# A change to a kernel

A Trainium2 kernel in raw Bass. Each change is traced through the code before it is run; then its result is given, and at the end why.

## The inputs

From the reference program:

~~~python
D_MODEL = 1024
BATCH = 1
SEQ = 2048
DEPTH = 1
DEC_BATCH = 8
DEC_SEQ = 4
PAST_LEN = 2048
PAGE_SIZE = 128
HEAD_DIM = 64
ATT_WIDTH = D_MODEL // 2
ATT_HEADS = ATT_WIDTH // HEAD_DIM
SSM_WIDTH = D_MODEL - ATT_WIDTH
SSM_CH = 16
SSM_GROUPS = SSM_WIDTH // SSM_CH
SSM_STATE = 64
DILATIONS = ((128, 1), (512, 4), (2048, 16))
MAX_SPAN = max(w for w, _ in DILATIONS)
Q_BLOCK = 128
FFN_HIDDEN = -(-8 * D_MODEL // (3 * 256)) * 256
N_MOD = 6
EPS = 1e-6
kernel_name = 'hymba_s5_longnet_decode_step'
~~~

The reference program's inputs, by name, type and shape:

~~~text
x_prompt: float32 [1, 2048, 1024]
x_sample: float32 [8, 4, 1024]
cache_k: float32 [1, 8, 2048, 8, 64]
cache_v: float32 [1, 8, 2048, 8, 64]
state_ssm_re: float32 [1, 8, 32, 64]
state_ssm_im: float32 [1, 8, 32, 64]
c_prompt: float32 [1, 1024]
c_sample: float32 [8, 1024]
norm1_g: float32 [1, 1024]
norm2_g: float32 [1, 1024]
w_ada: float32 [1, 1024, 6144]
b_ada: float32 [1, 6144]
w_in: float32 [1, 1024, 2048]
q_gain: float32 [1, 64]
k_gain: float32 [1, 64]
ssm_a_re: float32 [1, 32, 64]
ssm_a_im: float32 [1, 32, 64]
ssm_log_dt: float32 [1, 32]
ssm_b_re: float32 [1, 32, 64, 16]
ssm_b_im: float32 [1, 32, 64, 16]
ssm_c_re: float32 [1, 32, 16, 64]
ssm_c_im: float32 [1, 32, 16, 64]
ssm_d: float32 [1, 512]
w_glu: float32 [1, 512, 512]
attn_out_g: float32 [1, 512]
ssm_out_g: float32 [1, 512]
w_out: float32 [1, 1024, 1024]
w_gate: float32 [1, 1024, 2816]
w_up: float32 [1, 1024, 2816]
w_down: float32 [1, 2816, 1024]
~~~

## The kernel

This version passes the check below. Parts that the changes do not touch are left out, as marked.

~~~python
import concourse.bass as bass
from concourse import mybir
from contextlib import ExitStack
import math
F32 = mybir.dt.float32
F32R = mybir.dt.float32r
ALU = mybir.AluOpType
ACT = mybir.ActivationFunctionType
AX = mybir.AxisListType
D = 1024
SEQ = 2048
NB, TS = 8, 4
NS = NB * TS
# ... lines 14 to 19 left out
FF = 2816
# ... lines 21 to 23 left out
class Steps:
    def __init__(self, eng, sem, base=0):
        self.eng, self.sem, self.base, self.n = eng, sem, base, 0
# ... lines 27 to 29 left out
    def wait(self):
        self.eng.wait_ge(self.sem, self.base + self.n)
# ... lines 32 to 34 left out
class Pool_:
# ... lines 36 to 38 left out
    def sb(self, name, shape, dt=F32):
        return self.ctx.enter_context(self.nc.sbuf_tensor(name + self.suffix, shape, dt))
    def ps(self, name, shape):
        return self.ctx.enter_context(self.nc.psum_tensor(name + self.suffix, shape, F32))
    def sem(self, name):
        handle = self.ctx.enter_context(self.nc.semaphore(name + self.suffix))
        self.nums.append(handle.num)
        return handle
# ... lines 47 to 62 left out
    def __init__(self, add, i=None, mult=0):
        self.add, self.i, self.mult = add, i, mult
# ... lines 65 to 90 left out
def wait(eng, sem, value):
    if not isinstance(value, int) or value > 0:
        eng.wait_ge(sem, value)
# ... lines 94 to 113 left out
def attention_stage(nc, t, const):
# ... lines 115 to 167 left out
    with ExitStack() as ctx:
        P = Pool_(nc, ctx)
# ... lines 170 to 188 left out
        (turned, out_act, out_dve, scored, masked, exped, valued, oT_sb, oT_back, o_sb) = (
            P.sem("a_" + x) for x in ("turned", "outa", "outd", "sc", "mk", "ex", "pv", "ots", "otb", "ob"))
        block = ctx.enter_context(nc.Block())
        def wait_turned(eng, u):
            eng.wait_ge(turned, turn_index[u] + 1)
        def wait_out(eng, u):
            eng.wait_ge((out_dve, out_act)[by_act(u)], out_count[u])
        def turn_bank(u):
            return t_ps[turn_index[u] % 2]
        def turned_out(eng, move, u):
            wait_turned(eng, u)
# ... lines 200 to 206 left out
            else:
                i, x = u
                if i >= 2:
                    eng.wait_ge(valued, i - 1)
# ... lines 211 to 247 left out
        def _(pe):
            ident = const["ident"]
# ... lines 250 to 253 left out
            def turn_rows(u):
# ... lines 255 to 260 left out
                mm.then_inc(turned, 1)
# ... lines 262 to 276 left out
            def probs(i):
                n, quad = divmod(i, 2)
                pe.wait_ge(exped, i + 1)
                for u in units(i):
# ... lines 281 to 285 left out
                    mm.then_inc(turned, 1)
# ... lines 287 to 326 left out
        def _(act):
# ... lines 328 to 337 left out
            def oT_out(n):
# ... lines 339 to 341 left out
                act.activation(oT[:, n % 2].rearrange("p j n -> p (j n)"), o_ps[n % 2][:, :], ACT.Copy).then_inc(oT_sb, 1)
# ... lines 343 to 405 left out
def front_stage(nc, t, const, keep):
# ... lines 407 to 422 left out
    with ExitStack() as ctx:
        P = Pool_(nc, ctx)
# ... lines 425 to 465 left out
        ident, eps, sgn, nsgn = (const[v] for v in ("ident", "eps", "sgn", "nsgn"))
# ... lines 467 to 487 left out
        def load_mod_bias(eng, r):
            for c in range(4):
                n = r * W2 + c * 512
                eng.dma_start(mod[32 * c:32 * c + NC, :], b_ada_v[:, n:n + 512].broadcast_to([NC, 512])).then_inc(d_ba if r else d_ba0, 16)
        def store_mod(eng, r):
            for c in range(4):
                n = r * W2 + c * 512
                eng.dma_start(t["mod"][:, n:n + 512], mod[32 * c:32 * c + NC, :]).then_inc(d_mst, 16)
        def load_octet(eng, o):
            gs = slice(o * OCT, (o + 1) * OCT)
            for dst, (top, bottom) in ((bA, ("ssm_b_re", "ssm_b_im")), (bJ, ("ssm_b_im", "ssm_b_re"))):
                for part, name in enumerate((top, bottom)):
                    eng.dma_start(dst[part * ST:(part + 1) * ST], t[name][gs].rearrange("g n c -> n g c")).then_inc(d_oct, 16)
            for j, name in enumerate(("ssm_c_re", "ssm_c_im", "ssm_c_im", "ssm_c_re")):
                eng.dma_start(cin[:, j, :], t[name][gs].rearrange("g c n -> (g c) n")).then_inc(d_oct, 16)
        @block.sync
        def _(sp):
# ... lines 505 to 524 left out
            for n in range(T):
# ... lines 526 to 556 left out
                if n == LAST - 2:
# ... lines 558 to 560 left out
                    sp.dma_start(h[0:NS, :], t["norm1_g"].rearrange("(o n) -> o n", o=1).broadcast_to([NS, D])).then_inc(d_sg, 16)
# ... lines 562 to 584 left out
        def _(act):
# ... lines 586 to 614 left out
            def turned(n):
# ... lines 616 to 621 left out
                act.activation(hT[:, n % 2, 0, :, 0:r], hT_ps[:, :].rearrange("p (k n) -> p k n", n=128)[:, :, 0:r], ACT.Copy).then_inc(hT_hi, 1)
            def rounded(k):
                act.wait_ge(d_win[k], 16)
                act.wait_ge(s_mm, 1)
                act.activation(w[1][k][:, :], w_raw[0][k][:, :], ACT.Copy).then_inc(w_hi, 1)
            norm(0)
            act.wait_ge(spread, 1)
            act.activation(B[:, :], out_ps[:, 0:D], ACT.Copy).then_inc(s_B, 1)
# ... lines 630 to 639 left out
            for n in range(T):
# ... lines 641 to 651 left out
                if 1 <= n <= UNITS:
                    act.wait_ge(s_wt, n)
                    act.wait_ge(d_zw, 16 * (n - 1))
                    act.activation(wT[:, :, :, :].rearrange("p a g c -> p (a g c)"), psY[:, :], ACT.Copy).then_inc(s_wTo, 1)
# ... lines 656 to 658 left out
                act.activation(vu[0:r, 0:AW], out_ps[0:r, D:D + AW], ACT.Copy).then_inc(v_out, 1)
# ... lines 660 to 662 left out
                act.activation(vu[0:r, AW:D], out_ps[0:r, D + AW:2 * D], ACT.Copy).then_inc(u_out, 1)
        @block.tensor
        def _(pe):
# ... lines 666 to 715 left out
            def product(n, c, k):
# ... lines 717 to 722 left out
            def turn_w(u):
# ... lines 724 to 730 left out
                for a, v in enumerate((wA, wJ)):
                    for g in range(UG):
                        mm = pe.transpose(psY[:, (a * UG + g) * 128:(a * UG + g + 1) * 128], v[:, g].rearrange("p s c -> p (s c)"), ident[:, :])
# ... lines 734 to 755 left out
            for k in range(KT):
                pe.wait_ge(w_lo, k + 1)
                for c in range(4):
                    product(0, c, k)
                if k == 5:
                    turn(1)
            for n in range(1, T):
                pe.wait_ge(hT_lo, n + 1)
                for c in range(4):
                    pe.wait_ge((qk_normed, qk_normed, v_out, u_out)[c], n)
                    for k in range(KT):
                        product(n, c, k)
                    between(n, c)
        @block.vector
        def _(dve):
# ... lines 771 to 843 left out
            def ahead(n):
# ... lines 845 to 859 left out
            def octet(o, ps):
# ... lines 861 to 878 left out
                dve.tensor_scalar(cA[:, :, :].rearrange("p g c -> p (g c)"), ps[:, 0:128], sgn[:, :], None, ALU.mult)
                dve.tensor_scalar(cJ[:, :, :].rearrange("p g c -> p (g c)"), ps[:, 128:256], -1.0, None, ALU.mult).then_inc(s_small, 1)
                dve.wait_ge(s_small, o + 1)
            def unit(u):
# ... lines 883 to 908 left out
            def toeplitz_out(u):
# ... lines 910 to 914 left out
                for g in range(UG):
                    last = dve.scalar_tensor_tensor(m_sb[:, j + g, 0:CH], ident[0:CH, 0:CH], dT[:, u * UG + g:u * UG + g + 1],
# ... lines 917 to 925 left out
            ahead(0)
# ... lines 927 to 930 left out
            ahead(1)
            for k in range(6, KT):
                rest(k)
            for n in range(T):
# ... lines 935 to 937 left out
                if n + 1 == LAST:
                    dve.wait_ge(d_sA, 32)
                    dve.wait_ge(d_sg, 16)
                    dve.scalar_tensor_tensor(A[0:NS, :], A[0:NS, :], 1.0, h[0:NS, :], ALU.add, ALU.mult).then_inc(scaled, 1)
                    dve.wait_ge(scaled, 2)
                if 1 < n + 1 < T:
                    ahead(n + 1)
                dve.wait_ge(qk_sq, n + 1)
                dve.tensor_reduce(hss[0:r, 0, :], qk[0:r, :].rearrange("p (a d) -> p a d", d=HD), AX.X, ALU.add).then_inc(qk_ss, 1)
# ... lines 947 to 958 left out
                if n < UNITS:
                    unit(n)
# ... lines 961 to 1042 left out
def state_space_stage(nc, t, const, keep):
    UT = 4
    AHEAD_T, AHEAD_V = 3, 2
    WIDE = NCH + NB
    with ExitStack() as ctx:
        P = Pool_(nc, ctx)
# ... lines 1049 to 1067 left out
        ps_t = [P.ps(f"y_ps_t{x}", [128, 512]) for x in range(2)]
        ps_v = [[P.ps(f"y_ps_v{x}{a}", [128, 512]) for a in range(2)] for x in range(2)]
        ps_y = [P.ps(f"y_ps_y{x}", [128, 512]) for x in range(2)]
        d_w, d_t, d_m = (P.sem2("y_" + x) for x in ("dw", "dt", "dm"))
        d_u = [P.sem(f"y_du{x}") for x in range(BLKS)]
        (d_us, d_h, d_y, d_f, zeroed, grouped, trp, uTs, v_ps, gmul, gsub, hl_made, scanned, turned, fin_made, yp, ya, hinp, h0s, h0t, has, hlp, finp, tails) = (
# ... lines 1074 to 1084 left out
        def tables(g):
            b, j = divmod(g, GB)
            return zc[:, b % 2, Z_T:Z_COLS].rearrange("p (a g k) -> p a g k", a=2, g=GB)[:, :, j, :]
        def part(g, at):
            b, j = divmod(g, GB)
            return zc[:, b % 2, at + j * 128:at + (j + 1) * 128]
        @block.sync
        def _(sp):
# ... lines 1093 to 1095 left out
            def load_zc(b):
                for c0, c1, sem in ((Z_W, Z_M, d_w), (Z_T, Z_COLS, d_t), (Z_M, Z_T, d_m)):
                    sp.dma_start(zc[:, b % 2, c0:c1], t["zc"][b, :, c0:c1]).then_inc(sem[b % 2], 16)
# ... lines 1099 to 1125 left out
        def _(pool):
            pool.memset(uSg[:, :, 0:TS, :], 0.0)
            pool.memset(H[:, :, :, 0:1], 0.0).then_inc(zeroed, 1)
            for g in range(GROUPS):
# ... lines 1130 to 1136 left out
                pool.tensor_tensor(H[:, q, 1, 1:], tabs[:, 1, :], G[:, q, :], ALU.mult).then_inc(turned, 1)
# ... lines 1138 to 1140 left out
        def _(act):
            def turned_in(g):
# ... lines 1143 to 1145 left out
                act.activation(uT[:, g % UT, :], ps_t[g % 2][:, 0:WIDE], ACT.Copy).then_inc(uTs, 1)
            def group(b):
# ... lines 1148 to 1150 left out
                if b == 0:
                    act.wait_ge(d_us, 16)
                    act.activation(uSg[:, :, TS:, :].rearrange("p g s c -> p s g c"), uS[:, :, :].rearrange("p s (g c) -> p s g c", g=GROUPS), ACT.Copy)
                for h in range(HALF):
                    last = act.activation(ug[:, b % 2, h].rearrange("p g s c -> p s g c"), u[:, b % 2, h].rearrange("p s (g c) -> p s g c", g=GB), ACT.Copy)
# ... lines 1156 to 1159 left out
            for g in range(GROUPS):
# ... lines 1161 to 1165 left out
                ps = ps_y[g % 2]
                act.activation(y[:, :, :, channels(g)], ps[:, 0:256].rearrange("p (h s c) -> p h s c", h=HALF, s=LC), ACT.Gelu_apprx_tanh)
                act.activation(yS[:, :, channels(g)], ps[0:NB, 256:256 + TS * CH].rearrange("p (s c) -> p s c", s=TS),
                               ACT.Gelu_apprx_tanh).then_inc(ya, 1)
        @block.tensor
        def _(pe):
            ident = const["ident"]
            def transposes(g):
# ... lines 1174 to 1179 left out
                for h in range(HALF):
                    pe.transpose(bank[:, h * 128:(h + 1) * 128], ug[:, g // GB % 2, h, g % GB].rearrange("p s c -> p (s c)"), ident[:, :])
                pe.transpose(bank[:, NCH:WIDE], uSg[:, g].rearrange("p s c -> p (s c)"), ident[0:NB, 0:NB]).then_inc(trp, 1)
# ... lines 1183 to 1192 left out
            def outputs(g):
                ps, r = ps_y[g % 2], g % UT
# ... lines 1195 to 1201 left out
                pe.matmul(ps[0:NB, 256:256 + TS * CH], uT[:, r, NCH:WIDE], m[:, TS * CH:], start=True, stop=False)
                pe.matmul(ps[0:NB, 256:256 + TS * CH], h0[:, 0, g, :], c[:, 0:TS * CH], start=False, stop=True)
                pe.wait_ge(turned, g + 1)
                for h in range(HALF):
                    o, at = ps[:, h * 128:(h + 1) * 128], slice(h * 128, (h + 1) * 128)
# ... lines 1207 to 1210 left out
            for g in range(AHEAD_T):
                transposes(g)
                if g == 0:
                    pe.wait_ge(d_h, 64)
                    for a in range(2):
                        for r in range(2):
                            mm = pe.transpose(ps_y[0][:, a * 256 + r * 128:a * 256 + (r + 1) * 128],
                                              hin[:, r, 2 * a:2 * a + 2, :].rearrange("p a n -> p (a n)"), ident[:, :])
# ... lines 1219 to 1221 left out
            for g in range(GROUPS):
# ... lines 1223 to 1226 left out
                if g == GROUPS - 1:
                    pe.wait_ge(uTs, GROUPS)
                    pe.wait_ge(hl_made, GROUPS)
                    for r in range(2):
                        mm = pe.transpose(ps_t[0][:, r * 128:(r + 1) * 128], hl[:, r * 4:(r + 1) * 4, :].rearrange("p b g -> p (b g)"), ident[:, :])
# ... lines 1232 to 1234 left out
            pe.matmul(ps_t[1][0:GROUPS, 0:128], fin[:, 0, :], ident[:, :], start=True, stop=False)
# ... lines 1236 to 1273 left out
    name, new, dst, dstn, sem = (("cache_k", "k_new", "kt", "kn", "d_k"), ("cache_v", "v_new", "vt", "vn", "d_v"))[which]
    slot = slots[n % S_RING]
    dst, dstn, sem, seq = slot[dst], slot[dstn], slot[sem], t[name][n]
# ... lines 1277 to 1281 left out
def sample_attention_stage(nc, t, const):
# ... lines 1283 to 1289 left out
    with ExitStack() as ctx:
        P = Pool_(nc, ctx)
        slots = const["sample"] + sample_slots(nc, P, range(S_HELD, S_RING))
        kt, vt, kn, vn, d_k, d_v = ([slot[x] for slot in slots] for x in ("kt", "vt", "kn", "vn", "d_k", "d_v"))
        qs = P.sb("b_q", [NS, AW])
# ... lines 1295 to 1303 left out
        ps_t = [P.ps(f"b_ps_t{x}", [128, 512]) for x in range(3)]
        ps_s = [P.ps(f"b_ps_s{x}", [128, 512]) for x in range(3)]
        ps_p = P.ps("b_ps_p", [128, 512])
        ps_o = P.ps("b_ps_o", [128, 512])
# ... lines 1308 to 1312 left out
        def turned_out(eng, i):
            n, g = divmod(i, GT)
            if g in BY_ACT:
                eng.wait_ge(kTa, n * len(BY_ACT) + BY_ACT.index(g) + 1)
            else:
                eng.wait_ge(kTd, n * len(BY_DVE) + BY_DVE.index(g) + 1)
# ... lines 1319 to 1366 left out
        def _(pe):
            ident = const["ident"]
            rows8 = ident[:, :].rearrange("p (j i) -> p j i", i=32)[:, :, 0:ROWS8]
            def transposes(n):
                p = n % S_RING
                pe.wait_ge(d_k[p], 64 * (n // S_RING + 1))
                for g in range(GT):
# ... lines 1374 to 1378 left out
                    for j in range(PAIRS):
                        cols = slice(j * 128, (j + 1) * 128)
                        if g < S_TILES:
                            mm = pe.transpose(ps_t[i % 3][:, cols], kt[p][:, g, cols], ident[:, :])
                        else:
                            mm = pe.transpose(ps_t[i % 3][:, j * S_NEW:(j + 1) * S_NEW], kn[p][:, cols], ident[0:S_NEW, 0:S_NEW])
                    mm.then_inc(kTp, 1)
            def scores(n):
# ... lines 1387 to 1390 left out
                for b, (c0, c1) in enumerate(BANKS):
                    for j in range(PAIRS):
                        mm = pe.matmul(ps_s[b][32 * j:32 * j + 32, 0:c1 - c0], qz[:, n, j, :], kT[:, j, c0:c1], start=True, stop=True)
# ... lines 1394 to 1417 left out
            for j in range(PAIRS):
                mm = pe.transpose(ps_t[0][:, j * NS:(j + 1) * NS], qs[:, j * 128:(j + 1) * 128], ident[0:NS, 0:NS])
# ... lines 1420 to 1430 left out
        def _(act):
            def keys_out(n, gs):
                for g in gs:
# ... lines 1434 to 1437 left out
                    act.activation(keys_dst(g), keys_src(i), ACT.Copy).then_inc(kTa, 1)
            keys_out(0, BY_ACT)
            for n in range(NB):
# ... lines 1441 to 1450 left out
                act.activation(outs[:, n, :], ps_o[:, 0:128], ACT.Copy, scale=rden[:, :]).then_inc(omd, 1)
        @block.vector
        def _(dve):
# ... lines 1454 to 1462 left out
            for e in range(2):
                half = slice(e * HD, (e + 1) * HD)
                last = dve.tensor_copy(qz[half, :, :, e:ROWS8:2].rearrange("p n j t -> p j n t"),
                                       ps_t[0][half, 0:PAIRS * NS].rearrange("p (j n t) -> p j n t", j=PAIRS, n=NB))
# ... lines 1467 to 1469 left out
            for n in range(NB):
# ... lines 1471 to 1475 left out
                for b, (c0, c1) in enumerate(BANKS):
                    mx = dve.tensor_tensor_reduce(pr[:, c0:c1], ps_s[b][:, 0:c1 - c0], mask[:, c0:c1], 1.0, -3e38, ALU.add, ALU.max,
# ... lines 1478 to 1480 left out
                dve.tensor_reduce(top[:, :], tops[:, :], AX.X, ALU.max).then_inc(s_top, 1)
# ... lines 1482 to 1494 left out
RAW_C = 4
def mix_stage(nc, t, const):
    TILES = SEQ // 128 + 1
    LAST = TILES - 1
# ... lines 1499 to 1501 left out
    with ExitStack() as ctx:
        P = Pool_(nc, ctx)
        w_out = P.sb("c_wout", [128, 2, KT, D], F32R)
        w_glu = P.sb("c_wglu", [128, 2, KS, SW], F32R)
        raw = P.sb("c_raw", [128, RAW_C, D])
# ... lines 1507 to 1526 left out
        ps_yT = P.ps("c_ps_yT", [128, 512])
        ps_glu = P.ps("c_ps_glu", [128, 512])
        ps_mT = P.ps("c_ps_mT", [128, D])
        ps_w = P.ps("c_ps_w", [128, D])
        ps_h = P.ps("c_ps_h", [128, D])
        d_raw = [P.sem(f"c_draw{i}") for i in range(RAW_C)]
        d_gain, d_mod = P.sem("c_dgain"), P.sem("c_dmod")
        d_ot, d_x, d_1, d_h = P.sem2("c_dot"), P.sem2("c_dx"), P.sem2("c_d1"), const["h2_stored"]
# ... lines 1535 to 1540 left out
        def rows(n):
            return NS if n == LAST else 128
# ... lines 1543 to 1548 left out
        def piece(i):
            return raw[:, i % RAW_C, :]
# ... lines 1551 to 1555 left out
        def _(sp):
            def load_piece(i):
                if i >= RAW_C:
                    sp.wait_ge(w_lo, i - RAW_C + 1)
                if i < G_PIECES:
                    sp.dma_start(piece(i).rearrange("p (k n) -> p k n", k=2),
                                 t["w_glu"].rearrange("(k p) n -> p k n", p=128)[:, 2 * i:2 * i + 2, :]).then_inc(d_raw[i % RAW_C], 16)
                else:
                    k = i - G_PIECES
                    sp.dma_start(piece(i), t["w_out"][k * 128:(k + 1) * 128, :]).then_inc(d_raw[i % RAW_C], 16)
            def load_y(n):
                sp.dma_start(y[0:rows(n), n % 4, :], t["y"][at(n), :]).then_inc(d_y[n % 4], 16)
            def load_ot(n):
                if n == LAST:
                    sp.dma_start(ot[0:NS, n % 2, 0, 0:AW], t["att_new"]).then_inc(d_ot[n % 2], 16)
# ... lines 1571 to 1590 left out
            for which, dst in ((2, gate1), (4, A2), (3, B2)):
                load_modulation(sp, t, dst[:, 0], which, d_mod, False)
                load_modulation(sp, t, dst[0:NS, 1], which, d_mod, True)
# ... lines 1594 to 1597 left out
            for n in range(TILES):
                if n + 4 < TILES:
                    sp.wait_ge(ymd, n + 1)
                    load_y(n + 4)
                if n + 3 < TILES:
# ... lines 1603 to 1606 left out
                if 1 <= n and n + 1 < TILES:
# ... lines 1608 to 1611 left out
            for p in range(2):
                sp.wait_ge(d_1[p], 16 * ((TILES + 1 - p) // 2))
        @block.gpsimd
        def _(pool):
            for n in range(TILES):
# ... lines 1617 to 1619 left out
            for p in range(2):
                pool.wait_ge(d_h[p], 16 * ((TILES + 1 - p) // 2))
        @block.tensor
        def _(pe):
            ident = const["ident"]
            def turn_y(n):
# ... lines 1626 to 1629 left out
                for k in range(KS):
                    mm = pe.transpose(ps_yT[:, k * 128:k * 128 + r], y[0:r, n % 4, k * 128:(k + 1) * 128], ident[0:r, 0:r])
# ... lines 1632 to 1643 left out
            def turn_m(n):
# ... lines 1645 to 1648 left out
                for k in range(KT):
                    mm = pe.transpose(ps_mT[:, k * 128:k * 128 + r], m[0:r, k * 128:(k + 1) * 128], ident[0:r, 0:r])
# ... lines 1651 to 1667 left out
            def turn_h(n):
# ... lines 1669 to 1672 left out
                for k in range(KT):
                    mm = pe.transpose(ps_h[:, k * 128:k * 128 + r], h2[0:r, n % 2, k * 128:(k + 1) * 128], ident[0:r, 0:r])
                mm.then_inc(h_turned, 1)
            for n in range(-3, TILES + 1):
                for f, i in ((project, n), (turn_h, n - 1), (turn_m, n + 1), (gates, n + 2), (turn_y, n + 3)):
                    if 0 <= i < TILES:
                        f(i)
        @block.scalar
        def _(act):
            def weights(i):
                act.wait_ge(d_raw[i % RAW_C], 16 * (i // RAW_C + 1))
                if i < G_PIECES:
                    act.activation(piece_dst(i, 0), piece(i), ACT.Copy).then_inc(w_hi, 1)
                else:
# ... lines 1687 to 1689 left out
                    act.activation(piece_dst(i, 0), piece(i), ACT.Copy, scale=gain[:, k:k + 1]).then_inc(w_hi, 1)
            def y_out(n):
# ... lines 1692 to 1695 left out
                act.activation(yT[:, 0, :, 0:r], by_k(ps_yT, r), ACT.Copy).then_inc(yT_hi, 1)
# ... lines 1697 to 1718 left out
            def part_roots(n):
                r = rows(n)
                act.wait_ge(squares, 2 * n + 2)
                act.activation(ss[0:r, n % 2, 1, 0:2], ss[0:r, n % 2, 0, 0:2], ACT.Sqrt, scale=1.0 / AW, bias=const["eps"][0:r, :]).then_inc(roots, 1)
            def x1_roots(n):
                r = rows(n)
                act.wait_ge(x1_square, n + 1)
                act.activation(ss[0:r, n % 2, 1, 2:3], ss[0:r, n % 2, 0, 2:3], ACT.Sqrt, scale=1.0 / D, bias=const["eps"][0:r, :]).then_inc(x1_root, 1)
            def merge(n):
# ... lines 1728 to 1731 left out
                act.activation(m[0:r, 0:AW], oa[0:r, n % 2, :], ACT.Copy, scale=ss[0:r, n % 2, 2, 0:1]).then_inc(md, 1)
                act.activation(m[0:r, AW:], ym[0:r, :], ACT.Copy, scale=ss[0:r, n % 2, 2, 1:2]).then_inc(md, 1)
            def h_out(n):
# ... lines 1735 to 1738 left out
                act.activation(h2T[:, n % 2, 0, :, 0:r], by_k(ps_h, r), ACT.Copy).then_inc(hT_hi, 1)
            def m_out(n):
# ... lines 1741 to 1744 left out
                act.activation(mT[:, 0, :, 0:r], by_k(ps_mT, r), ACT.Copy).then_inc(mT_hi, 1)
            for i in range(G_PIECES):
                weights(i)
            for n in range(-3, TILES + 1):
                for f, i in ((gate_of, n + 1), (weigh, n + 2), (x1_squares, n - 1), (part_squares, n + 1), (x1_roots, n - 1), (part_roots, n + 1),
                             (merge, n + 1), (h_out, n - 1), (m_out, n + 1), (y_out, n + 3)):
                    if 0 <= i < TILES:
# ... lines 1752 to 1759 left out
        def _(dve):
# ... lines 1761 to 1780 left out
            def combine(n):
                if n >= 2:
                    dve.wait_ge(md, 2 * n - 2)
                if n == LAST:
                    dve.tensor_copy(oa[0:NS, n % 2, :], ot[0:NS, n % 2, 0, 0:AW]).then_inc(merged, 1)
# ... lines 1786 to 1843 left out
            for n in range(-3, TILES + 1):
                for f, i in ((gated, n + 1), (combine, n + 2), (x1_inverse, n - 1), (part_inverse, n + 1), (normed, n - 1), (residual, n), (h_rest, n - 1),
                             (m_rest, n + 1), (y_rest, n + 3), (gaps, n + 3)):
                    if n == 0 and f is residual:
                        dve.wait_ge(d_mod, 16 * 7)
                        for j, r in ((0, 128), (1, NS)):
# ... lines 1850 to 1852 left out
                    if 0 <= i < TILES:
# ... lines 1854 to 1859 left out
                        weights(i)
FB = 4
FCUTS = (((0, 512),), ((0, 512),), ((0, 512),), ((0, 272), (272, 544)))
FW = (512, 512, 512, 544)
HC = FF // 128
UP_PIECES = 2 * HC
HALF_PIECES = HC // 2
PIECES = UP_PIECES + 2 * HALF_PIECES
RAW, SPLIT = 4, 4
def ffn_stage(nc, t, const):
    UBASE = [HC * sum(len(c) for c in FCUTS[:b]) for b in range(FB + 1)]
    TILES = [[(j * 128, 128) for j in range(4)] + ([(416, NS)] if FW[b] > 512 else []) for b in range(FB)]
    TBASE = [2 * sum(len(x) for x in TILES[:b]) for b in range(FB + 1)]
    def units(b):
        return [(n, c, UBASE[b] + n * len(FCUTS[b]) + c) for n in range(HC) for c in range(len(FCUTS[b]))]
    def up_bank(b, u, j):
        return 4 * (b % 2) + 2 * (u % 2) + j
    def down_bank(b, h, j):
# ... lines 1878 to 1884 stand in the diff
    def bank_free(b, h, j):
        bank = down_bank(b, h, j)
        if h == 1:
            for i in range(len(TILES[b])):
                if down_bank(b, 0, i) == bank:
                    return None, tile_at(b, 0, i) + 1
            return UBASE[b + 1], None
        if j == 4:
            return UBASE[b + 1], None
# ... lines 1894 to 1899 stand in the diff
            eng.wait_ge((gated, upped)[i % 2], UBASE[b] + (i // 2 + 1) * len(FCUTS[b]))
        else:
            h, q = divmod(i - UP_PIECES, HALF_PIECES)
# ... lines 1903 to 1909 stand in the diff
        aT = P.sb("f_aT", [128, 2, HC, 544], F32R)
        raw = P.sb("f_raw", [128, RAW, 1024])
        ws = P.sb("f_ws", [128, SPLIT, 2, 1024], F32R)
        gate2 = P.sb("f_gate2", [128, 2, D])
# ... lines 1914 to 1925 stand in the diff
        @block.sync
        def _(sp):
            def load_h(b):
                if b:
                    sp.wait_ge(upped, UBASE[b])
                for k in range(KT):
                    sp.dma_start(h2[:, :, k, 0:FW[b]].bitcast(F32), t["h2T"][:, :, k, b * 512:b * 512 + FW[b]]).then_inc(d_h[k], 16)
            load_h(0)
            for b in range(FB):
                for i in range(PIECES):
# ... lines 1936 to 1941 stand in the diff
                        dst = raw[:, p % RAW, :].rearrange("p (k n) -> p k n", k=KT)
                    else:
                        h, q = divmod(i - UP_PIECES, HALF_PIECES)
                        src = t["w_down"].rearrange("(k p) n -> p k n", p=128)[:, 2 * q:2 * q + 2, h * 512:(h + 1) * 512]
                        dst = raw[:, p % RAW, :].rearrange("p (k n) -> p k n", k=2)
                    sp.dma_start(dst, src).then_inc(d_raw[p % RAW], 16)
                    if b == 0 and i == RAW - 1:
                        for j in range(2):
                            rows = (slice(0, 128), slice(96, 128))[j]
                            load_modulation(sp, t, gate2[rows, j], 5, d_g, j == 1)
                    if i == UP_PIECES + 6 and b < FB - 1:
                        load_h(b + 1)
        @block.gpsimd
        def _(pool):
            moves = [(src, new, out, s) for src, new, out in (("cache_k", "k_new", "k_sample"), ("cache_v", "v_new", "v_sample")) for s in range(NB)]
            def move(i):
                src, new, out, s = moves[i]
                pool.dma_start(t[out][s, 0:PAST - TS, :], t[src][s, TS:PAST, :]).then_inc(d_m, 16)
                pool.dma_start(t[out][s, PAST - TS:PAST, :], t[new][s * TS:(s + 1) * TS, :]).then_inc(d_m, 16)
            def load_x(b, h):
                cols = slice(h * 512, (h + 1) * 512)
                before = 16 * (b * 2 + h + (1 if b == FB - 1 and h else 0))
# ... lines 1964 to 1967 left out
                if b == FB - 1:
                    pool.dma_start(yb[96:128, 4, :], t["x1"][SEQ:ROWS, cols]).then_inc(d_x, 16)
            for b in range(FB):
                load_x(b, 0)
                for i in range(4):
                    pool.wait_ge(product, UBASE[b] + (2 + 5 * i) * len(FCUTS[b]))
                    move(4 * b + i)
                for h in range(2):
                    if h:
                        load_x(b, 1)
                    halves = 2 * b + h + 1
                    pool.wait_ge(d_x, 16 * (halves + max(0, halves - 2 * FB + 2)))
                    for j, (_, r) in enumerate(TILES[b]):
                        n = tile_at(b, h, j)
                        rows = slice(0, 128) if r == 128 else slice(96, 128)
                        pool.wait_ge(turned, n + 1)
                        if r < 128:
                            pool.wait_ge(added, n)
                        pool.tensor_tensor(yb[rows, j, :], yb[rows, j, :], tmp[rows, n % 2, :], ALU.add).then_inc(added, 1)
                    cols = slice(h * 512, (h + 1) * 512)
                    pool.wait_ge(added, tile_at(b, h, len(TILES[b]) - 1) + 1)
                    pool.dma_start(t["y_prompt"][b * 512:b * 512 + 512, cols].rearrange("(j p) n -> p j n", p=128), yb[:, 0:4, :]).then_inc(d_y, 16)
                    if b == FB - 1:
                        pool.dma_start(t["y_sample"][:, cols], yb[96:128, 4, :]).then_inc(d_y, 16)
            pool.wait_ge(d_m, 16 * 4 * NB)
# ... lines 1993 to 1998 stand in the diff
                    c0, c1 = FCUTS[b][c]
                    if u - UBASE[b] >= 2:
                        pe.wait_ge(product, u - 1)
                    elif b:
                        pe.wait_ge(turned, tile_at(b - 1, 0, 3) + 1)
                    for j in range(2):
                        p = b * PIECES + 2 * n + j
                        if c == 0:
                            pe.wait_ge(w_lo, p + 1)
                        out = ps[up_bank(b, u, j)][:, 0:c1 - c0]
                        for k in range(KT):
                            if u == UBASE[b] and j == 0:
                                pe.wait_ge(d_h[k], 16 * (b + 1))
                            for x, (a, y) in enumerate(((0, 0), (0, 1), (1, 0))):
                                mm = pe.matmul(out, ws[:, p % SPLIT, a, k * 128:(k + 1) * 128], h2[:, y, k, c0:c1],
                                               start=(k == 0 and x == 0), stop=(k == KT - 1 and x == 2))
                        mm.then_inc((gated, upped)[j], 1)
                for h in range(2):
                    for q in range(HALF_PIECES):
                        p = b * PIECES + UP_PIECES + h * HALF_PIECES + q
                        pe.wait_ge(w_lo, p + 1)
                        for k in (2 * q, 2 * q + 1):
# ... lines 2021 to 2032 stand in the diff
                                                   start=(k == 0 and x == 0), stop=(k == HC - 1 and x == 2))
                                if k == HC - 1:
# ... lines 2035 to 2040 stand in the diff
                act.wait_ge(d_raw[p % RAW], 16 * (p // RAW + 1))
# ... lines 2042 to 2047 stand in the diff
                    for p in range(SPLIT):
                        rounded(p)
                for n, c, u in units(b):
                    c0, c1 = FCUTS[b][c]
                    act.wait_ge(gated, u + 1)
                    if u >= 2:
                        act.wait_ge(product, u - 1)
                    act.activation(sl[:, u % 2, 0:c1 - c0], ps[up_bank(b, u, 0)][:, 0:c1 - c0], ACT.Silu).then_inc(silued, 1)
# ... lines 2056 to 2068 stand in the diff
                dve.wait_ge(w_hi, p + 1)
                dve.tensor_tensor(ws[:, p % SPLIT, 1], raw[:, p % RAW], ws[:, p % SPLIT, 0].bitcast(F32), ALU.subtract).then_inc(w_lo, 1)
            def scaled(b, h, j):
                _, r = TILES[b][j]
                n = tile_at(b, h, j)
                rows, g = (slice(0, 128), 0) if r == 128 else (slice(96, 128), 1)
                cols = slice(h * 512, (h + 1) * 512)
                dve.wait_ge(down, n + 1)
                if n >= 2:
                    dve.wait_ge(added, n - 1)
                dve.tensor_tensor(tmp[rows, n % 2, :], ps[down_bank(b, h, j)][rows, :], gate2[rows, g, cols], ALU.mult).then_inc(turned, 1)
            for b in range(FB):
                base = b * PIECES
# ... lines 2082 to 2087 stand in the diff
                        dve.wait_ge(added, TBASE[b] - 1 + u - UBASE[b])
                    dve.wait_ge(silued, u + 1)
                    dve.wait_ge(upped, u + 1)
                    dve.tensor_tensor(tmp[:, u % 2, 0:c1 - c0], sl[:, u % 2, 0:c1 - c0], ps[up_bank(b, u, 1)][:, 0:c1 - c0], ALU.mult).then_inc(product, 1)
                    dve.wait_ge(a_hi, u + 1)
                    dve.tensor_tensor(aT[:, 1, n, c0:c1], tmp[:, u % 2, 0:c1 - c0], aT[:, 0, n, c0:c1].bitcast(F32), ALU.subtract).then_inc(a_lo, 1)
                    if c == len(FCUTS[b]) - 1:
                        for j in range(2):
                            rest(base + 2 * n + j + SPLIT)
                if b == 0:
                    dve.wait_ge(d_g, 32)
                for h in range(2):
                    for q in range(HALF_PIECES):
                        p = base + UP_PIECES + h * HALF_PIECES + q + SPLIT
                        if p < FB * PIECES:
                            rest(p)
                    for j in range(len(TILES[b])):
                        scaled(b, h, j)
def constants(nc, P):
    ident = P.sb("ident", [128, 128])
# ... lines 2108 to 2113 left out
    with block_ctx as block:
        @block.gpsimd
        def _(pool):
            pool.memset(ident[:, :], 0.0).then_inc(s_ident, 1)
            pool.wait_ge(s_ident, 1)
            pool.affine_select(out=ident[:, :], in_=ident[:, :], compare_op=ALU.not_equal, fill=1.0,
# ... lines 2120 to 2132 left out
    return {"ident": ident, "eps": eps, "sgn": sgn, "nsgn": nsgn, "turn": turn}
def build(nc, t, stages=("proj", "ssm", "att", "satt", "mix", "ffn")):
    for name, shape in (("mod", [1 + NB, NMOD * D]), ("q", [ROWS, AW]), ("k_new", [NS, AW]), ("v_new", [NS, AW]),
                        ("u", [ROWS, SW]), ("y", [ROWS, SW]), ("zc", [BLKS, 128, Z_COLS]), ("o", [len(DILATIONS), SEQ, OROW]),
                        ("att_new", [NS, AW]), ("x1", [ROWS, D]), ("h2T", [128, 2, KT, ROWS])):
        if name not in t:
            t[name] = nc.dram_tensor("scratch_" + name, shape, F32, kind="Internal").ap()
    with ExitStack() as ctx:
        P = Pool_(nc, ctx)
        const = constants(nc, P)
        const.update(o_stored=P.sem2("o_stored"), h2_stored=P.sem2("h2_stored"), windows_moved=P.sem("windows_moved"),
                     **{"pool_" + v: P.sem("pool_" + v) for v in ("bias", "gain", "octet", "zero", "table")})
        keep = {"pw": P.sb("keep_pw", [128, 2, GROUPS, LC + 1]), "rho8": P.sb("keep_rho8", [128, GROUPS]), **const}
        if "proj" in stages:
            front_stage(nc, t, const, keep)
        if "ssm" in stages:
            state_space_stage(nc, t, const, keep)
        with ExitStack() as held:
            const["sample"] = sample_slots(nc, Pool_(nc, held), range(S_HELD))
            attention_stage(nc, t, const)
            sample_attention_stage(nc, t, const)
        if "mix" in stages:
            mix_stage(nc, t, const)
        if "ffn" in stages:
            ffn_stage(nc, t, const)
# ... lines 2158 to 2161 left out
OUTS = (('y_prompt', (SEQ, D), (1, SEQ, D)), ('y_sample', (NS, D), (NB, TS, D)),
# ... lines 2163 to 2166 left out
FLAT = {'x_prompt': (SEQ, D), 'x_sample': (NS, D), 'cache_k': (NB, PAST, AW), 'cache_v': (NB, PAST, AW),
# ... lines 2168 to 2185 left out
~~~

## The check

Each version is built for the chip and then run in the instruction-level simulator with its race detector on. The run must end, and the outputs must be finite and agree with the reference within bounds. A version can fail by a data race, a semaphore race, a deadlock, NaN or inf, wrong values, a read of memory that it has not written, or a refusal by the build. The simulator fills memory that was never written with NaN and refuses most reads of bytes that still belong to an earlier tile.

## Change 1, to the kernel above

~~~diff
--- before.py
+++ after.py
@@ -1878,7 +1878,7 @@
         near, far = 4 * (b % 2), 4 * (1 - b % 2)
         if h == 0:
             return (far + j) if j < 4 else near
-        order = [near, near + 1, near + 2, near + 3] if len(TILES[b]) == 4 else [near + 1, near + 2, near + 3, far, far + 1]
+        order = [near, near + 1, near + 2, near + 3] if len(TILES[b]) == 4 else [near + 1, near + 2, far, far + 1, near + 3]
         return order[j]
     def tile_at(b, h, j):
         return TBASE[b] + h * len(TILES[b]) + j
@@ -1894,6 +1894,8 @@
         if b == 0:
             return None, None
         return None, TBASE[b]
+    SAHEAD = 2
+    SAMPLE_FROM = (FB - 1) * PIECES + UP_PIECES
     def piece_freed(eng, p):
         b, i = divmod(p, PIECES)
         if i < UP_PIECES:
@@ -1903,7 +1905,7 @@
             if q < HALF_PIECES - 1:
                 eng.wait_ge(w_used, (2 * b + h) * (HALF_PIECES - 1) + q + 1)
             else:
-                eng.wait_ge(down, TBASE[b] + (h + 1) * len(TILES[b]))
+                eng.wait_ge(down, TBASE[b] + h * len(TILES[b]) + 4)
     with ExitStack() as ctx:
         P = Pool_(nc, ctx, "_f")
         h2 = P.sb("f_h2", [128, 2, KT, 544], F32R)
@@ -1914,12 +1916,15 @@
         sl = P.sb("f_sl", [128, 2, 512])
         tmp = P.sb("f_tmp", [128, 2, 512])
         yb = P.sb("f_y", [128, 5, 512])
+        fold = P.sb("f_fold", [128, NS])
+        aS = P.sb("f_aS", [128, HC, NS])
         ps = [P.ps(f"f_ps{x}", [128, 512]) for x in range(8)]
         d_h = [P.sem(f"f_dh{k}") for k in range(KT)]
         d_raw = [P.sem(f"f_draw{x}") for x in range(RAW)]
         d_g, d_x, d_y = P.sem("f_dg"), P.sem("f_dx"), P.sem("f_dy")
         (w_hi, w_lo, w_used, gated, upped, silued, product, a_hi, a_lo, down, turned, added) = (P.sem("f_" + v) for v in (
             "w_hi", "w_lo", "w_used", "gated", "upped", "silued", "product", "a_hi", "a_lo", "down", "scaled", "added"))
+        fold_made, in_parts, parts_out = (P.sem("f_" + v) for v in ("fold_made", "in_parts", "parts_out"))
         d_m = const["windows_moved"]
         block = ctx.enter_context(nc.Block())
         w_in = {n: t[n].rearrange("(k p) n -> p k n", p=128) for n in ("w_gate", "w_up")}
@@ -1936,6 +1941,8 @@
                     p = b * PIECES + i
                     if p >= RAW:
                         sp.wait_ge(w_lo, p - RAW + 1)
+                        if p - RAW >= SAMPLE_FROM:
+                            sp.wait_ge(in_parts, p - RAW - SAMPLE_FROM + 1)
                     if i < UP_PIECES:
                         n, j = divmod(i, 2)
                         src = w_in[("w_gate", "w_up")[j]][:, :, n * 128:(n + 1) * 128]
@@ -1993,6 +2000,29 @@
             pool.wait_ge(d_y, 16 * (2 * FB + 2))
         @block.tensor
         def _(pe):
+            def bank_ready(b, h, j):
+                unit, tile = bank_free(b, h, j)
+                if unit is not None:
+                    pe.wait_ge(product, unit)
+                if tile is not None:
+                    pe.wait_ge(turned, tile)
+            def sample_parts(b, h, q):
+                p = b * PIECES + UP_PIECES + h * HALF_PIECES + q
+                pe.wait_ge(d_raw[p % RAW], 16 * (p // RAW + 1))
+                if q == 0:
+                    bank_ready(b, h, 4)
+                for k in (2 * q, 2 * q + 1):
+                    if h == 0:
+                        pe.wait_ge(a_lo, UBASE[b] + (k + 1) * len(FCUTS[b]))
+                    c = k % 4
+                    mm = pe.matmul(ps[down_bank(b, h, 4)][32 * c:32 * c + NS, :], aS[:, k, :], raw[:, p % RAW, (k % 2) * 512:(k % 2 + 1) * 512],
+                                   start=(k < 4), stop=(k >= HC - 4))
+                mm.then_inc(in_parts, 1)
+            def sample_sum(b, h):
+                pe.wait_ge(parts_out, h + 1)
+                if h == 0:
+                    pe.wait_ge(fold_made, 1)
+                pe.matmul(ps[down_bank(b, h, 4)][96:96 + NS, :], fold[:, :], sl[:, h, :], start=True, stop=True).then_inc(down, 1)
             for b in range(FB):
                 C = len(FCUTS[b])
                 for n, c, u in units(b):
@@ -2021,12 +2051,10 @@
                             if h == 0:
                                 pe.wait_ge(a_lo, UBASE[b] + (k + 1) * C)
                             for j, (at, r) in enumerate(TILES[b]):
+                                if r < 128:
+                                    continue
                                 if k == 0:
-                                    unit, tile = bank_free(b, h, j)
-                                    if unit is not None:
-                                        pe.wait_ge(product, unit)
-                                    if tile is not None:
-                                        pe.wait_ge(turned, tile)
+                                    bank_ready(b, h, j)
                                 for x, (a, y) in enumerate(((0, 0), (0, 1), (1, 0))):
                                     mm = pe.matmul(ps[down_bank(b, h, j)][:, :], aT[:, a, k, at:at + 128],
                                                    ws[:, p % SPLIT, y, (k % 2) * 512:(k % 2 + 1) * 512],
@@ -2035,6 +2063,17 @@
                                     mm.then_inc(down, 1)
                         if q < HALF_PIECES - 1:
                             mm.then_inc(w_used, 1)
+                        if len(TILES[b]) > 4:
+                            ahead = h * HALF_PIECES + q + SAHEAD
+                            if h and q == 1:
+                                sample_sum(b, 0)
+                            if h == 0 and q == 0:
+                                for i in range(SAHEAD):
+                                    sample_parts(b, 0, i)
+                            if ahead < 2 * HALF_PIECES:
+                                sample_parts(b, *divmod(ahead, HALF_PIECES))
+                    if len(TILES[b]) > 4 and h:
+                        sample_sum(b, 1)
         @block.scalar
         def _(act):
             def rounded(p):
@@ -2042,6 +2081,9 @@
                 if p >= SPLIT:
                     piece_freed(act, p - SPLIT)
                 act.activation(ws[:, p % SPLIT, 0], raw[:, p % RAW], ACT.Copy).then_inc(w_hi, 1)
+            def parts(b, h):
+                act.wait_ge(in_parts, (h + 1) * HALF_PIECES)
+                act.activation(sl[:, h, :], ps[down_bank(b, h, 4)][:, :], ACT.Copy).then_inc(parts_out, 1)
             for b in range(FB):
                 base = b * PIECES
                 if b == 0:
@@ -2056,13 +2098,19 @@
                     if n == 0 and c == 0 and b:
                         act.wait_ge(down, TBASE[b])
                     act.wait_ge(product, u + 1)
+                    if c1 > 512:
+                        act.activation(aS[:, n, :], tmp[:, u % 2, 512 - c0:c1 - c0], ACT.Copy)
                     act.activation(aT[:, 0, n, c0:c1], tmp[:, u % 2, 0:c1 - c0], ACT.Copy).then_inc(a_hi, 1)
                     if c == len(FCUTS[b]) - 1:
                         for j in range(2):
                             rounded(base + 2 * n + j + SPLIT)
                 for i in range(UP_PIECES, PIECES):
+                    if len(TILES[b]) > 4 and i == UP_PIECES + HALF_PIECES - 1:
+                        parts(b, 0)
                     if base + i + SPLIT < FB * PIECES:
                         rounded(base + i + SPLIT)
+                if len(TILES[b]) > 4:
+                    parts(b, 1)
         @block.vector
         def _(dve):
             def rest(p):
@@ -2082,6 +2130,7 @@
                 if b == 0:
                     for p in range(SPLIT):
                         rest(p)
+                    dve.tensor_reduce(fold[:, :], const["ident"][:, :].rearrange("p (c i) -> p i c", c=4), AX.X, ALU.add).then_inc(fold_made, 1)
                 for n, c, u in units(b):
                     c0, c1 = FCUTS[b][c]
                     if b and u - UBASE[b] < 2:
~~~

### Trace

**Step 1, the hunks.**
- `down_bank`: order for the five-tile block.
- `SAHEAD = 2`, `SAMPLE_FROM`: new constants.
- `piece_freed`: new `down` target for the last piece of a half.
- Allocations: `fold` [128,32], `aS` [128,22,32].
- Semaphores: `fold_made`, `in_parts`, `parts_out`.
- SP: raw reload also waits on `in_parts`.
- PE: `bank_ready`, `sample_parts`, `sample_sum`; the sample tile leaves the main loop.
- ACT: `parts`, and a write of `aS`.
- DVE: `fold` reduce.

**Step 2, constants and banks.** HC=22, UP_PIECES=44, HALF_PIECES=11, PIECES=66. UBASE=[0,22,44,66,110], TBASE=[0,8,16,24,34]. Only b=3 has five tiles, with near=4 and far=0. Half 0 uses banks 0,1,2,3,4. Half 1 now uses 5,6,0,1,7. `bank_free(3,1,·)` gives product 110 for banks 5 and 6, turned 25 and 26 for banks 0 and 1, and product 110 for bank 7. `bank_free(3,0,4)` gives product 110. Up banks at b=3 are 4 to 7, and product 110 follows the last silu and product read of each. No half 1 tile touches bank 4, so a late `sample_sum(3,0)` there meets no other writer.

**Step 3, order of `down`.** Does count n+1 still name tile n? Half 0 main tiles raise it to 25..28 at q=10, `sample_sum(3,0)` at h=1, q=1 gives 29, half 1 main tiles give 30..33, and `sample_sum(3,1)` gives 34. `scaled` waits n+1 with n=28 for (0,4) and 33 for (1,4). The numbering matches. `piece_freed` for (3,0,q=10) waits 24+4=28, which the last main matmul of that half reaches. For b<3 the value equals the old one (TBASE+4 and TBASE+8).

**Step 4, the sample accumulation.** `ps[...][32*c:32*c+NS, :]` with c=k%4 puts four groups in four quadrants of one bank. Starts are k=0..3, one per quadrant; stops are k=18,19,20,21, at c=2,3,0,1. Does one start clear another group's bits? The Trainium skill, on PSUM, bounds the zero region by the quadrants written, so the groups are independent. Start partitions 0/32/64/96 are legal column tiles. Operands are fp32: `aS[:, k, :]` is [128,32], `raw` is [128,512] with k%2 at column 512, matching the load's `(k n)` layout. Output [32,512] fits a bank.

**Step 5, `aS`.** Unit c=1 has c0=272, c1=544, so `tmp[:, u % 2, 240:272]` is 32 columns, the samples. The `aS` write carries no increment; the next ACT instruction increments `a_hi`, DVE then `a_lo`, and PE waits `a_lo` at 66+2(k+1). The Trainium skill's PSUM page calls the ScalarE queue strict FIFO, with increments firing on completion. Would the detector accept an earlier ACT write under a later increment? The SSM stage does just that: `y[...]` then `yS[...]).then_inc(ya, 1)`. The same `a_hi` covers the read of `tmp` before DVE reuses it. Half 1 needs no new `a_lo` wait, since half 0 already covered every k.

**Step 6, raw slots.** PE waits `d_raw[p % RAW]` at 16·(p//4+1). The reload of p+4 waits both `w_lo` of p and `in_parts` of p, so one DMA per slot is in flight, and the PE read ends before the overwrite. First trip: q=0 issues parts 0,1,2, and base+46 reloads over base+42, before `SAMPLE_FROM`. Piece base+48 waits in_parts 1. A middle trip: q=5 issues part 7 (in_parts 8), letting base+55 load, needed at q=9. Last: half 1 q=8 has ahead=21, in_parts 22.

**Step 7, is there a cycle?** ACT `parts(3,0)` stands before `rounded(base+58)` and needs in_parts 11, reached at h=0, q=8. PE up to q=8 needs w_lo for base+52; ACT can reach base+56 on w_used for q=8, and base+57 on w_used 70 from q=9. Part (1,0) at q=9 needs raw base+55, whose load needs w_lo of base+51. That is available.
DVE finishes `rest(base+58)` before blocking in `scaled(3,0,4)` on down 29. PE needs only w_lo for base+55 and base+56, turned 26 and parts_out 1 to get there; `scaled(3,0,0)` and `(3,0,1)` precede the block. The raw loads of base+56 and base+57 need w_lo of base+52 and base+53. After 29, DVE proceeds to base+59, which PE wants at h=1, q=4. Piece base+62 wants in_parts 15, issued just after the sum at q=1. Pool adds follow `turned` in the same tile order. No cycle appears.

**Step 8, the fold.** `"p (c i) -> p i c"` with c=4 gives i=32; the innermost reduce yields 1 where p%32==i. `sample_sum` therefore adds the four quadrants and puts sample i at row 96+i, matching `gate2[96:128, 1]` and `yb[96:128, 4]`. All 128 rows of the bank were written before ACT copies them. `fold_made` guards its first read.
`sl` slots 0 and 1: could ACT overwrite them while DVE reads? PE waited product 110 before raising `in_parts`, on which `parts` waits. PE writes bank 4 again only after parts_out 1, and DVE reads it only after down 29. Bank 7 is ordered the same way by parts_out 2 and down 34. ACT copying bank 4 runs beside PE on banks 0..3 and 7, so no collision.

**Step 9, values.** The sample product becomes plain fp32 instead of three split terms, no less exact. `aT` columns 512..543 are merely unused.

**Step 10, space in bytes per partition.** h2 34816, aT 95744, raw 16384, ws 32768, gate2 8192, sl 4096, tmp 4096, yb 10240 give 206336. `fold` 128 and `aS` 2816 make 209280. Outer: ident 512, rho8 128, keep_pw 2·32·9·4=2304 (LC=8 from the 256-column y bank), so 212224. The Trainium skill puts usable space near 208 KiB. That leaves about 600 for `eps`, `sgn`, `nsgn`, `turn`; their allocations are left out. A [128,128] `turn` would take 512 and still fit with a column each for the rest. The total cannot be closed, and this is a residual risk. Three more semaphores are a small growth.

**Step 11, forecast.** No printed line shows a race, a cycle, or a wrong index. The riskiest new access is PE reading `raw` ahead of the split pieces, closed by `sp.wait_ge(in_parts, p - RAW - SAMPLE_FROM + 1)`. The bank 4 reuse is closed by the new order and `parts_out`. The tight SBUF sum is the main doubt. A pass is expected.

Verdict before the run: it passes the check (chance of passing: 83 in 100).

### Result

The version passed the check.

## Why change 1 passed

A near version deadlocked:

~~~text
DeadlockException: Deadlock detected!
simulate(): machine quiescent with 46 timeline(s) still parked — deadlock:
  core 0 I-16138: parked on SemWait { wait: SyncWait { sync_type: semaphore, id: 213, ant_name: Some("f_in_parts_f"), wait_mode: sem_ge_imm, wait_value: Some(14), wait_reg: None }, receive_overhead_ns: 0 }
  core 0 I-16283: parked on SemWait { wait: SyncWait { sync_type: semaphore, id: 216, ant_name: Some("f_scaled_f"), wait_mode: sem_ge_imm, wait_value: Some(25), wait_reg: None }, receive_overhead_ns: 35 }
[cut]
~~~

From that version to this one:

~~~diff
--- before.py
+++ after.py
@@ -1906,5 +1906,5 @@
                 eng.wait_ge(w_used, (2 * b + h) * (HALF_PIECES - 1) + q + 1)
             else:
-                eng.wait_ge(down, TBASE[b] + (h + 1) * len(TILES[b]))
+                eng.wait_ge(down, TBASE[b] + h * len(TILES[b]) + 4)
     with ExitStack() as ctx:
         P = Pool_(nc, ctx, "_f")
~~~

The riskiest place is the wait that frees the last weight slot of half 0 in the last block. `rounded(base+58)` calls `piece_freed` for base+54, and this version waits for `down` 24+0+4=28, which the fourth main tile raises at q=10. DVE can then finish `rest(base+58)` and run `scaled(3,0,0)`, which raises `turned` to 25.

The near version waited for 24+5=29. The change makes `sample_sum(b, 0)` raise count 29 only at h=1, q=1. Before that, PE must pass h=1, q=0, where bank 0 needs `turned` 25. DVE comes to `scaled(3,0,0)` only after `rest(base+58)`, which needs ACT's `w_hi`. So ACT waits for PE, PE for DVE, and DVE for ACT.

The message fits: `f_scaled_f` 25 is Pool's wait before its add of tile 24, the same count that PE's bank wait needs, and `f_in_parts_f` 14 is SP's load of base+61, stopped because part 13 follows q=0 of half 1. The PE, ACT and DVE waits are not in the uncut lines; they follow from the code.

In the passing kernel before the change, all five tiles raised `down` inside half 0, so 29 was safe there. The rule comes from the code: a wait may not need a count that is raised only behind the waiter.

The trace in hindsight. The forecast was right. Step 3 decided it: "waits 24+4=28, which the last main matmul of that half reaches"; step 7 added that DVE finishes `rest(base+58)` before it blocks on `down` 29. Step 8's list of banks beside ACT's copy of bank 4 leaves out 5 and 6, which half 1 may also be writing; neither is bank 4. Step 10 rested on left-out allocations; its 212224 bytes recount correctly, and the build settles that the kernel fits. The pass also settles for the checker step 5's uncounted `aS` write and step 7's search for a cycle. Behaviour on a chip was not run.

To carry over. When a change delays one of the increments counted by a slot-freeing wait, recompute that wait's target and follow the waiter, its consumers and the producer of the delayed count to see whether they now form a cycle.
